# A change to a kernel

A Trainium2 kernel in raw Bass. Each change is traced through the code before it is run; then its result is given, and at the end why.

## The inputs

From the reference program:

~~~python
D_MODEL = 2048
BATCH = 1
SEQ = 256
DEPTH = 2
CHUNK = 64
EPS = 1e-6
RET_HEADS = 8
RET_DK = 128
RET_DV = 128
RET_QK_WIDTH = RET_HEADS * RET_DK
RET_WIDTH = RET_HEADS * RET_DV
LRU_WIDTH = D_MODEL // 2
LRU_BLOCKS = 8
LRU_BW = LRU_WIDTH // LRU_BLOCKS
CONV_WIDTH = 4
LRU_C = 8.0
HYB_IN = 2 * RET_QK_WIDTH + 2 * RET_WIDTH + 2 * LRU_WIDTH
HYB_OUT = RET_WIDTH + LRU_WIDTH
ROPE_BASE = 10000.0
ATT_HEADS = 32
ATT_KV = 4
ATT_GROUP = ATT_HEADS // ATT_KV
ATT_HD = 64
ATT_QKV = (ATT_HEADS + 2 * ATT_KV) * ATT_HD
WINDOW = 128
WIN_CHUNKS = WINDOW // CHUNK
FF = 4 * D_MODEL
N_EVEN = (DEPTH + 1) // 2
N_ODD = DEPTH // 2
kernel_name = 'hybrid_retention_rglru_swa_sink_trunk'
_drawn_inputs = setup_inputs
def setup_inputs(seed: int = 0) -> dict:
    key = jax.random.key(seed)
    ks = jax.random.split(key, 20)
    f32 = jnp.float32
    nrm = lambda k, shape, scale: jax.random.normal(k, shape, f32) * scale
    u = jax.random.uniform(ks[10], (N_EVEN, LRU_WIDTH), f32, 0.9, 0.999)
    a0 = u ** (1.0 / LRU_C)
    lam = jnp.log(a0) - jnp.log1p(-a0)
    return {
        'x': nrm(ks[0], (BATCH, SEQ, D_MODEL), 1.0),
        'norm_mix_w': 1.0 + nrm(ks[1], (DEPTH, D_MODEL), 0.02),
        'norm_mlp_w': 1.0 + nrm(ks[2], (DEPTH, D_MODEL), 0.02),
        'final_norm_w': 1.0 + nrm(ks[3], (D_MODEL,), 0.02),
        'hyb_w_in': nrm(ks[4], (N_EVEN, D_MODEL, HYB_IN), D_MODEL ** -0.5),
        'ret_norm_w': 1.0 + nrm(ks[5], (N_EVEN, RET_WIDTH), 0.02),
        'lru_conv_w': nrm(ks[6], (N_EVEN, CONV_WIDTH, LRU_WIDTH), CONV_WIDTH ** -0.5),
        'lru_conv_b': nrm(ks[7], (N_EVEN, LRU_WIDTH), 0.01),
        'lru_w_a': nrm(ks[8], (N_EVEN, LRU_BLOCKS, LRU_BW, LRU_BW), LRU_BW ** -0.5),
        'lru_b_a': nrm(ks[9], (N_EVEN, LRU_WIDTH), 0.01),
        'lru_w_x': nrm(ks[11], (N_EVEN, LRU_BLOCKS, LRU_BW, LRU_BW), LRU_BW ** -0.5),
        'lru_b_x': nrm(ks[12], (N_EVEN, LRU_WIDTH), 0.01),
        'lru_lambda': lam,
        'hyb_w_out': nrm(ks[13], (N_EVEN, HYB_OUT, D_MODEL), HYB_OUT ** -0.5),
        'attn_w_qkv': nrm(ks[14], (N_ODD, D_MODEL, ATT_QKV), D_MODEL ** -0.5),
        'attn_sinks': nrm(ks[15], (N_ODD, ATT_HEADS), 0.5),
        'attn_w_out': nrm(ks[16], (N_ODD, ATT_HEADS * ATT_HD, D_MODEL), (ATT_HEADS * ATT_HD) ** -0.5),
        'mlp_w_up': nrm(ks[17], (DEPTH, D_MODEL, FF), D_MODEL ** -0.5),
        'mlp_w_down': nrm(ks[18], (DEPTH, FF, D_MODEL), FF ** -0.5),
    }
def setup_inputs(seed=0):
    import zlib
    import numpy as np
    out = dict(_drawn_inputs(seed))
    spreads = {}
    factors = {'norm_mix_w': 2.779,
     'final_norm_w': 8.704,
     'ret_norm_w': 6.304,
     'lru_conv_b': 3.024,
     'lru_b_a': 64.0,
     'lru_b_x': 64.0,
     'attn_sinks': 64.0,
     'norm_mlp_w': 8.0}
    for name, (base, spread) in spreads.items():
        noise = np.random.default_rng([zlib.crc32(name.encode()), seed]).standard_normal(out[name].shape)
        drawn = base * np.exp(spread * noise) if base else spread * noise
        out[name] = __import__('jax').numpy.asarray(drawn.astype(out[name].dtype))
    for name, factor in factors.items():
        out[name] = (out[name] * factor).astype(out[name].dtype)
    return out
~~~

## The kernel

This version passes the check below. Parts that the changes do not touch are left out, as marked.

~~~python
from contextlib import ExitStack
import numpy as np
import concourse.bass as bass
from concourse import mybir
from concourse.alu_op_type import AluOpType as ALU
ACT = mybir.ActivationFunctionType
F32 = mybir.dt.float32
F32R = mybir.dt.float32r
AX_X = mybir.AxisListType.X
P = 128
QUAD = 32
QUADRANTS = P // QUAD
D_MODEL = 2048
SEQ = 256
TT = SEQ // P
KT = D_MODEL // P
NB = 512
COLS = D_MODEL // NB
FF = 4 * D_MODEL
CHUNKS = FF // D_MODEL
CHUNK = 64
# ... lines 22 to 25 left out
LRU_BLOCKS = 8
LG = LRU_BLOCKS // 2
# ... lines 28 to 32 left out
KV = 4
# ... lines 34 to 38 left out
HALVES = 8
RING = 4
AHEAD = 4
MIX_IN = [("xb", 0), ("gate", 0), ("q", 0), ("k", 0), ("v", 0), ("g", 0),
          ("xb", 1), ("gate", 1), ("q", 1), ("k", 1), ("v", 1), ("g", 1)]
MIX_COL = {"q": 0, "k": 2, "v": 4, "g": 6, "xb": 8, "gate": 10}
RESIDUAL = [("res", j) for j in range(COLS)]
def mlp_blocks(last_kind):
    blocks = []
    for c in range(CHUNKS):
        blocks += [("up", j) for j in range(COLS)]
        blocks += [(last_kind if c == CHUNKS - 1 else "down", j) for j in range(COLS)]
    return blocks
BLOCKS = (MIX_IN + RESIDUAL + mlp_blocks("res")
          + [("kv", 0)] + [("aq", g) for g in range(KV)] + RESIDUAL + mlp_blocks("fin"))
NBLK = len(BLOCKS)
MIX_OUT0 = len(MIX_IN)
MLP0 = MIX_OUT0 + COLS
QKV0 = MLP0 + 2 * CHUNKS * COLS
ATT_OUT0 = QKV0 + 1 + KV
MLP1 = ATT_OUT0 + COLS
PERIOD = 2 * COLS
NORM_OF = [0] * MIX_OUT0 + [None] * COLS + [1] * 32 + [2] * (1 + KV) + [None] * COLS + [3] * 32
BY_ACT = {"xb", "gate", "q", "k", "v", "g", "kv", "aq", "up"}
TURNED = {"xb", "gate", "q", "k", "g", "kv", "aq", "up", "res"}
BY_QUADRANT = {"up", "res"}
# ... lines 65 to 88 stand in the diff
        out.append(out[-1] + (each if kind in kinds else 0))
    return out
INIT_HALVES = 2 * COLS
N_EVAC_ACT = total(BY_ACT, TT)
# ... lines 93 to 100 stand in the diff
    def __init__(self, b, i=None):
        self.b, self.i = b, i
    def plus(self, start, per):
        return start if self.i is None else self.i * per + start
    def halves(self, n):
        return self.plus(self.b * HALVES + n, PERIOD * HALVES)
    def count(self, table, at, more=0):
        x = self.b + at
        per = table[x + PERIOD] - table[x] if self.i is not None else 0
        return self.plus(table[x] + more, per)
def run_slots(engine, body):
    def line(first, last):
        for b in range(first, last):
            body(Slot(b))
    line(0, MLP0 + 1)
    with engine.Fori(0, CHUNKS - 1) as i:
        for b in range(MLP0 + 1, MLP0 + 1 + PERIOD):
            body(Slot(b, i))
    line(MLP0 + 1 + PERIOD * (CHUNKS - 1), MLP1 + 1)
    with engine.Fori(0, CHUNKS - 1) as i:
        for b in range(MLP1 + 1, MLP1 + 1 + PERIOD):
            body(Slot(b, i))
    line(MLP1 + 1 + PERIOD * (CHUNKS - 1), NBLK + 1)
def row_groups(b):
    return [0, 2, 3, 1] if MIX_OUT0 <= b < MIX_OUT0 + COLS else [0, 1, 2, 3]
# ... lines 126 to 136 left out
def build(nc, t):
    ctx = ExitStack()
    with ctx:
# ... lines 140 to 152 left out
        turn = sb("turn", [P, TT, NB])
# ... lines 154 to 162 left out
        soft = sb("soft", [P, 8, LRU_BLOCKS])
        AREA = 12300
        area = sb("area", [P, AREA])
        place = {"at": 0}
        def take(*shape):
            n = int(np.prod(shape))
            at = place["at"]
            place["at"] = at + n
            assert place["at"] <= AREA, (place["at"], AREA)
            v = area[:, at:at + n]
# ... lines 173 to 197 left out
        place["at"] = 0
        kk_t = take(KV, SEQ)
        qq_t = take(PAIRS, SEQ)
        v_att = take(TT, KV * HD)
        v_even = take(2, KV * HD)
        probs = take(TT, GROUP, P)
        probs_t = take(TT, GROUP, P)
        sink = take(KV, GROUP)
# ... lines 206 to 225 left out
        half_used = sem("half_used")
        evac_act = sem("evac_act")
        evac_dve = sem("evac_dve")
        squared = sem("squared")
# ... lines 230 to 232 left out
        turned_hi = sem("turned_hi")
        turned_out = sem("turned_out")
# ... lines 235 to 258 left out
        lru_lo = sem("lru_lo")
# ... lines 260 to 286 left out
        def next_norm(b):
            return {MIX_OUT0: 1, MLP0: 2, ATT_OUT0: 3, MLP1: 4}[
                max(s for s in (MIX_OUT0, MLP0, ATT_OUT0, MLP1) if s <= b)]
        def stationary(b):
            from_b = (MIX_OUT0 <= b < MLP0 or ATT_OUT0 <= b < MLP1
                      or BLOCKS[b][0] == "down" or (b >= MLP0 and BLOCKS[b][0] in ("res", "fin")))
            return (b_hi, b_lo) if from_b else (a_hi, a_lo)
        def target(b):
            kind, j = BLOCKS[b]
            if kind == "up":
                return b_hi, b_lo, COLS * j, None
            if kind == "g":
                return b_hi, b_lo, HG * j, V_RET + HG * j
            return a_hi, a_lo, COLS * j, V_NORM[next_norm(b)] + COLS * j
        block = ctx.enter_context(nc.Block())
        @block.sync
        def _(sp):
            x_dram = t["x"].rearrange("a (t p) d -> p (a t) d", p=P)
            sp.dma_start(ident[:, :], t["ident"]).then_inc(ident_loaded, 16)
            def load_x(j):
                sp.dma_start(x[:, :, j * NB:(j + 1) * NB], x_dram[:, :, j * NB:(j + 1) * NB]).then_inc(x_loaded[j], 16)
            def load(slot, view):
                for q in range(UNITS):
                    b, k = piece(slot.b, 2 * q)
                    if slot.b == 0:
                        load_x(q)
                    else:
                        sp.wait_ge(lo_ready, slot.halves(2 * q + 2 - HALVES))
                    sp.dma_start(raw[:, q], view(row_groups(b)[k // 2], b - slot.b)).then_inc(raw_loaded[q], 16)
            def units(w):
                return w.rearrange("(g k p) (c n) -> c g p k n", p=P, k=KT // UNITS, n=NB)
            w_in = units(t["hyb_w_in"][0])
            for b, (kind, j) in enumerate(MIX_IN):
# ... lines 320 to 347 stand in the diff
                sp.wait_ge(y0_ready, j + 1)
                sp.wait_ge(y1_ready, j + 1)
                sp.dma_start(y_dram[:, :, j * NB:(j + 1) * NB], x[:, :, j * NB:(j + 1) * NB]).then_inc(stored, 16)
            sp.wait_ge(stored, 16 * COLS)
        @block.gpsimd
        def _(pool):
            nc.gpsimd.memset(xb_t[:, :, 0:TAPS - 1], 0.0).then_inc(zeroed, 1)
            rows = [("norm_mlp_w", 0, KT), ("norm_mix_w", 1, 2 * KT), ("norm_mlp_w", 1, 3 * KT)]
            for name, layer, r0 in rows:
                pool.dma_start(vec_rows[r0:r0 + KT, 0, :],
                               t[name][layer].rearrange("(k p) -> k p", p=P)).then_inc(vecs_loaded, 16)
            for name, r0, n in (("ret_norm_w", 0, 8), ("lru_conv_w", 8, 32), ("lru_conv_b", 40, 8),
                                ("lru_b_a", 48, 8), ("lru_b_x", 56, 8), ("lru_lambda", 64, 8)):
                src = t[name][0]
                src = src.rearrange("w (k p) -> (w k) p", p=P) if name == "lru_conv_w" else \
                    src.rearrange("(k p) -> k p", p=P)
                pool.dma_start(vec_rows[r0:r0 + n, 1, :], src).then_inc(vecs_loaded, 16)
            pool.dma_start(rope[:, :, :], t["rope"].rearrange("(t p) d -> p t d", p=P)).then_inc(rope_loaded, 16)
            def load_gate_w(half):
                for m, name in enumerate(("lru_w_a", "lru_w_x")):
                    pool.dma_start(gate_w[:, m], t[name][0, half * LG:(half + 1) * LG].rearrange(
                        "n c d -> c n d")).then_inc(gate_w_loaded, 16)
            def load_decay(half):
                pool.dma_start(decay[:, :, :], t["decay"][half * HG:(half + 1) * HG].rearrange(
                    "h p j -> p h j")).then_inc(decay_loaded, 16)
# ... lines 373 to 380 left out
            for n in range(LRU_BLOCKS):
# ... lines 382 to 386 left out
                pool.wait_ge(turned_out, INIT_HALVES + N_TURNED[1 + 6 * (n // LG) + 1])
# ... lines 388 to 395 left out
            pool.wait_ge(turned_out, INIT_HALVES + N_TURNED[MIX_OUT0])
# ... lines 397 to 400 left out
        def _(act):
            def cut_hi(slot, n):
                d, h = divmod(n, HALVES)
                if slot.b * HALVES + n >= NBLK * HALVES:
                    return
                if h % 2 == 0:
                    act.wait_ge(raw_loaded[h // 2], slot.plus(16 * (slot.b + d + 1), 16 * PERIOD))
                if slot.b * HALVES + n >= RING:
                    act.wait_ge(half_used, slot.halves(n - RING + 1))
                nc.scalar.activation(w_hi[:, h % RING], raw[:, h // 2, 2 * (h % 2):2 * (h % 2) + 2, :],
                                     ACT.Copy).then_inc(hi_ready, 1)
            def turned_parts(hi, kt, scale, n_turned, n_banks, by_quadrant=False):
                act.wait_ge(turned, n_turned)
                src = (turn if by_quadrant else bank)[:, n_banks, :].rearrange("p (k s) -> p k s", k=2)
                if scale is None:
                    nc.scalar.activation(hi[:, kt:kt + 2, :], src, ACT.Copy).then_inc(turned_hi, 1)
                else:
                    nc.scalar.activation(hi[:, kt, :], src[:, 0, :], ACT.Copy, scale=vec(scale))
                    nc.scalar.activation(hi[:, kt + 1, :], src[:, 1, :], ACT.Copy,
                                         scale=vec(scale + 1)).then_inc(turned_hi, 1)
            def square_sums(norm, j):
                for tt in range(TT):
                    if (norm, j, tt) != (0, 0, 0):
                        act.wait_ge(summed, TT * (COLS * norm + j) + tt)
                    nc.scalar.activation(junk[:, :], x[:, tt, j * NB:(j + 1) * NB], ACT.Square,
                                         accum_out=sums[:, norm, tt, j:j + 1]).then_inc(summed, 1)
            def root(norm):
                act.wait_ge(ms_ready, norm + 1)
# ... lines 429 to 435 stand in the diff
                    src = acc[:, b % 2, tt, :]
                    s = rinv[:, norm, tt:tt + 1]
                    if kind == "g":
                        nc.scalar.activation(sig_g[:, tt, :], src, ACT.Sigmoid, scale=s).then_inc(sig_g_done, 1)
                    if kind == "v":
                        ins = nc.scalar.activation(v_tok[:, tt, :], src, ACT.Copy, scale=s)
                    elif kind == "kv":
                        nc.scalar.activation(v_att[:, tt, :], src[:, KV * HD:], ACT.Copy, scale=s)
                        ins = nc.scalar.activation(
                            stage[:, tt, :].rearrange("p (g two d) -> p g two d", g=KV, two=2),
                            src[:, 0:KV * HD].rearrange("p (g d) -> p g d", g=KV).unsqueeze(2)
                            .broadcast_to([P, KV, 2, HD]), ACT.Copy, scale=s)
                    else:
                        ins = nc.scalar.activation(stage[:, tt, :], src, ACT.Relu if kind == "up" else ACT.Copy, scale=s)
                    ins.then_inc(evac_act, 1)
                if kind == "up":
                    for tt in range(TT):
                        act.wait_ge(evac_act, slot.count(N_EVAC_ACT, -1, tt + 1))
                        nc.scalar.activation(stage[:, tt, :], stage[:, tt, :], ACT.Square).then_inc(squared, 1)
            def lru(n, step):
                if step == 5:
                    act.wait_ge(gates_done, n + 1)
                    act.wait_ge(soft_ready, 1)
                    for m, col in enumerate((V_BA, V_BX)):
                        nc.scalar.activation(ri[:, m, :], bank[:, 3, m * SEQ:(m + 1) * SEQ], ACT.Sigmoid,
# ... lines 461 to 464 left out
                    act.wait_ge(sig_done, 2 * n + 1)
                    nc.scalar.activation(a_lru[:, :], ri[:, 0, :], ACT.Exp,
                                         scale=soft[:, 6, n:n + 1]).then_inc(a_done, 1)
                    nc.scalar.activation(th[:, :], ri[:, 0, :], ACT.Tanh,
                                         scale=soft[:, 7, n:n + 1]).then_inc(th_done, 1)
                if step == 7:
                    act.wait_ge(th_safe, n + 1)
                    nc.scalar.activation(th[:, :], th[:, :], ACT.Sqrt).then_inc(root_done, 1)
                if step == 9:
                    act.wait_ge(lru_done, n + 1)
                    nc.scalar.activation(b_hi[:, 8 + n, :], h_lru[:, :], ACT.Copy).then_inc(lru_hi, 1)
            def retention(half, k):
                if k == 4:
                    act.wait_ge(ret_out, half + 1)
                    for tt in range(TT):
                        nc.scalar.activation(o_tok[:, tt, :], bank[:, tt, :], ACT.Copy).then_inc(ret_evac, 1)
                if k == 6:
                    act.wait_ge(ret_ms_ready, half + 1)
                    nc.scalar.activation(ret_ms[:, :], ret_ms[:, :], ACT.Sqrt).then_inc(ret_rms_ready, 1)
            def attention(g, k):
                for tt in range(TT) if k == 3 else ():
                    n = TT * g + tt
                    act.wait_ge(max_done, n + 1)
                    for h in range(GROUP):
                        s = bank[:, 2 - 2 * tt + h // PAIRS, P * (h % PAIRS):P * (h % PAIRS) + P]
# ... lines 490 to 496 stand in the diff
                                         ACT.Copy).then_inc(att_hi, 1)
            def post(slot, k):
                b = slot.b - 1
# ... lines 500 to 511 stand in the diff
                                     slot.count(N_TURNED, -1, INIT_HALVES + m + 1), m, kind in BY_QUADRANT)
                if k == 4 and kind == "res" and j == COLS - 1:
                    root(next_norm(b))
            act.dma_start(vec_rows[0:KT, 0, :],
                          t["norm_mix_w"][0].rearrange("(k p) -> k p", p=P)).then_inc(norm0_loaded, 16)
            act.wait_ge(vecs_ready, 1)
            def x_parts(j):
                for m in range(2):
                    turned_parts(a_hi, COLS * j + 2 * m, COLS * j + 2 * m, 2 * j + m + 1, 2 * (j % 2) + m)
            for j in range(2):
                x_parts(j)
                cut_hi(Slot(0), 2 * j)
                cut_hi(Slot(0), 2 * j + 1)
            def first_slot(k):
                if k in (0, 2):
                    x_parts(2 + k // 2)
                if 3 <= k < 3 + COLS:
                    square_sums(0, k - 3)
                if k == 7:
                    root(0)
            def body(slot):
                for k in range(HALVES):
                    post(slot, k)
                    b = slot.b
# ... lines 536 to 541 left out
                    if slot.i is None and b - 1 >= 0 and b - 1 < NBLK:
                        kind, j = BLOCKS[b - 1]
# ... lines 544 to 547 left out
                        if kind == "aq":
# ... lines 549 to 558 left out
        def _(dve):
# ... lines 560 to 564 left out
            def cut_lo(slot, n):
                h = n % HALVES
                if slot.b * HALVES + n >= NBLK * HALVES:
                    return
                dve.wait_ge(hi_ready, slot.halves(n + 1))
                nc.vector.tensor_tensor(w_lo[:, h % RING], raw[:, h // 2, 2 * (h % 2):2 * (h % 2) + 2, :],
                                        w_hi[:, h % RING].bitcast(F32), ALU.subtract).then_inc(lo_ready, 1)
            def turned_parts(hi, lo, kt, scale, n_split, n_banks, by_quadrant=False):
                dve.wait_ge(turned_hi, n_split)
                src = (turn if by_quadrant else bank)[:, n_banks, :].rearrange("p (k s) -> p k s", k=2)
                if scale is None:
                    nc.vector.tensor_tensor(lo[:, kt:kt + 2, :], src, hi[:, kt:kt + 2, :].bitcast(F32),
                                            ALU.subtract).then_inc(turned_out, 1)
                else:
# ... lines 579 to 582 left out
                    ins.then_inc(turned_out, 1)
# ... lines 584 to 612 left out
            def softplus():
                lam = vecs[:, V_LAM:V_LAM + LRU_BLOCKS]
# ... lines 615 to 630 left out
            def lru(n, step):
                xb = xb_t[:, n % LG, :]
                if step == 2:
                    link(nc.vector.tensor_scalar(xc[:, :], xb[:, 0:SEQ], vec(V_CONV + n), vec(V_CB + n),
                                                 ALU.mult, ALU.add))
                    for tap in range(1, TAPS):
                        ins = nc.vector.scalar_tensor_tensor(
                            xc[:, :], xb[:, tap:tap + SEQ], vec(V_CONV + LRU_BLOCKS * tap + n), xc[:, :],
# ... lines 639 to 657 left out
                if step == 9:
                    dve.wait_ge(lru_hi, n + 1)
                    nc.vector.tensor_tensor(b_lo[:, 8 + n, :], h_lru[:, :], b_hi[:, 8 + n, :].bitcast(F32),
                                            ALU.subtract).then_inc(lru_lo, 1)
# ... lines 662 to 680 left out
                                                 ALU.mult))
            def attention(g, k):
                def scores(tt):
                    return bank[:, 2 - 2 * tt:4 - 2 * tt, :].rearrange("p e (q s) -> p (e q) s", q=PAIRS)
                if k == 0:
                    if g > 0:
                        dve.wait_ge(att_lo, TT * g)
                    nc.vector.memset(scores(0)[0:CHUNK, :, 0:CHUNK], MASKED).then_inc(masked, 1)
                if k in (2, 3):
                    tt = k - 2
                    n = TT * g + tt
                    dve.wait_ge(scores_done, n + 1)
                    dve.wait_ge(late_loaded, 16)
                    link(nc.vector.tensor_reduce(mx[:, tt, :], scores(tt), AX_X, ALU.max))
                    by_e = sink[:, g, :].rearrange("p (q e) -> p e q", e=2)
                    m = mx[:, tt, :].rearrange("p (e q) -> p e q", e=2)
                    link(nc.vector.scalar_tensor_tensor(m, m, SCALE, by_e, ALU.mult, ALU.max))
                    nc.vector.tensor_tensor(den_s[:, tt, :].rearrange("p (e q) -> p e q", e=2), by_e, m, ALU.subtract)
                    nc.vector.tensor_scalar(neg_m[:, tt, :], mx[:, tt, :], -1.0, None,
                                            ALU.mult).then_inc(max_done, 1)
                for tt in range(TT) if k == 3 else ():
                    n = TT * g + tt
                    dve.wait_ge(exp_done, n + 1)
                    link(nc.vector.tensor_tensor(den_i[:, tt, :], den[:, tt, :], den_s[:, tt, :], ALU.add))
                    link(nc.vector.reciprocal(den_i[:, tt, :], den_i[:, tt, :]))
# ... lines 706 to 725 stand in the diff
                    dve.wait_ge(evac_dve, slot.count(N_EVAC_DVE, 0))
                src = stage if kind == "up" else x[:, :, j * NB:(j + 1) * NB]
                src = src.rearrange("p t (k f c) -> p t k f c", k=COLS, f=QUADRANTS)
                dst = turn.rearrange("p m (k t a c) -> p t (m k) a c", k=2, t=TT, a=QUADRANTS)
                done = sum(n for tick, n in at.items() if tick < k)
                for n in range(done, done + at[k]):
                    a, f = divmod(n, QUADRANTS)
                    ins = nc.vector.transpose(dst[f * QUAD:(f + 1) * QUAD, :, :, a, :],
                                              src[a * QUAD:(a + 1) * QUAD, :, :, f, :])
                if k == max(at):
                    ins.then_inc(turned, 2)
            def plain_target(kind, j):
                if kind == "xb":
                    return lambda m: xb_t[:, 2 * m:2 * m + 2, TAPS - 1:]
                tile = {"gate": gate_t, "q": q_t, "k": k_t, "kv": kk_t, "aq": qq_t}[kind]
                return lambda m: tile[:, 2 * m:2 * m + 2, :]
            def post(slot, k):
                b = slot.b - 1
# ... lines 744 to 756 stand in the diff
                        rotate()
                    if kind == "g":
                        for tt in range(TT):
                            dve.wait_ge(evac_act, slot.count(N_EVAC_ACT, -1, tt + 1))
                            link(nc.vector.tensor_tensor(turn[:, tt, :], stage[:, tt, :], sig_g[:, tt, :], ALU.mult))
                            nc.vector.tensor_tensor(turn[:, tt, :], turn[:, tt, :], o_tok[:, tt, :],
                                                    ALU.mult).then_inc(gated, 1)
                    if kind == "kv":
                        dve.wait_ge(evac_act, slot.count(N_EVAC_ACT, 0))
                        nc.vector.memset(v_even[0:CHUNK, 0, :], 0.0)
                        nc.vector.tensor_copy(v_even[CHUNK:P, 0, :], v_att[0:CHUNK, 0, :])
                        nc.vector.tensor_copy(v_even[0:CHUNK, 1, :], v_att[CHUNK:P, 0, :])
# ... lines 769 to 775 stand in the diff
                            turned_parts(hi, lo, kt + 2 * m, None if scale is None else scale + 2 * m,
                                         slot.count(N_SPLIT, -1, INIT_HALVES + m + 1), m, kind in BY_QUADRANT)
                        elif kind in PLAIN:
                            dve.wait_ge(turned, slot.count(N_TURNED, -1, INIT_HALVES + m + 1))
# ... lines 780 to 786 stand in the diff
                if k == 5 and kind == "res" and j == COLS - 1:
                    inverse(next_norm(b))
            dve.wait_ge(vecs_turned, 1)
            nc.vector.tensor_copy(vecs[:, 0:KT], bank[:, 3, 0:KT]).then_inc(vecs_ready, 1)
            dve.wait_ge(vecs_ready, 1)
            def x_parts(j):
                for m in range(2):
                    turned_parts(a_hi, a_lo, COLS * j + 2 * m, COLS * j + 2 * m, 2 * j + m + 1, 2 * (j % 2) + m)
            for j in range(2):
                x_parts(j)
                cut_lo(Slot(0), 2 * j)
                cut_lo(Slot(0), 2 * j + 1)
            def first_slot(k):
                if k in (0, 2):
                    x_parts(2 + k // 2)
                if k == 5:
                    dve.wait_ge(vecs_turned, 2)
                    nc.vector.tensor_copy(vecs[:, KT:136], bank[:, 2, KT:136]).then_inc(vecs_ready, 1)
                if k == 7:
                    mean_square(0, TT * COLS)
            def body(slot):
                for k in range(HALVES):
                    post(slot, k)
                    b = slot.b
                    if slot.i is None and b == 0:
# ... lines 812 to 818 left out
                    if slot.i is None and b - 1 >= 0 and b - 1 < NBLK:
                        kind, j = BLOCKS[b - 1]
# ... lines 821 to 824 left out
                        if kind == "aq":
# ... lines 826 to 837 left out
        def _(pe):
            def products(slot, k):
                b, h = piece(slot.b, k)
                hi, lo = stationary(b)
                pe.wait_ge(lo_ready, slot.halves(k + 1))
                for e in range(2):
                    kt = 4 * row_groups(b)[h // 2] + 2 * (h % 2) + e
                    wh, wl = w_hi[:, k % RING, e, :], w_lo[:, k % RING, e, :]
                    first, last = h == 0 and e == 0, h == HALVES - 1 and e == 1
                    for tt in range(TT):
                        xh, xl = (s[:, kt, tt * P:(tt + 1) * P] for s in (hi, lo))
                        a = acc[:, b % 2, tt, :]
                        nc.tensor.matmul(a, xh, wh, start=first, stop=False)
                        nc.tensor.matmul(a, xh, wl, start=False, stop=False)
                        ins = nc.tensor.matmul(a, xl, wh, start=False, stop=last)
                ins.then_inc(half_used, 1)
# ... lines 854 to 862 left out
            def post(slot):
                b = slot.b - 1
                kind, j = BLOCKS[b]
                if kind not in TURNED - BY_QUADRANT:
                    return
                if kind in FROM_STAGE:
                    pe.wait_ge(evac_act, slot.count(N_EVAC_ACT, 0))
# ... lines 870 to 877 left out
                if kind == "aq" and j > 0:
                    pe.wait_ge(att_lo, TT * j)
                pe.wait_ge(turned_out, slot.count(N_TURNED, -1, INIT_HALVES))
                turn_block(src, 0)
            def lru_gates(n):
# ... lines 883 to 886 left out
                if n >= LG - 1:
                    pe.wait_ge(ret_decayed, HG * (1 if n < LRU_BLOCKS - 1 else 2))
# ... lines 889 to 891 left out
            def ret_score(half, h):
                if h == 0:
                    pe.wait_ge(turned_out, INIT_HALVES + N_TURNED[4 + 6 * half])
# ... lines 895 to 901 left out
            def ret_value(half, h):
                if h == 0:
                    pe.wait_ge(evac_act, N_EVAC_ACT[5 + 6 * half])
# ... lines 905 to 912 left out
            def retention(half, k):
                for what, h in {1: [(ret_score, 0), (ret_score, 1)],
                                2: [(ret_value, 0), (ret_score, 2), (ret_value, 1), (ret_score, 3)],
                                3: [(ret_value, 2), (ret_value, 3)]}.get(k, []):
                    what(half, h)
            def att_scores(g, tt):
                if tt == 0:
# ... lines 920 to 922 left out
                    pe.wait_ge(turned_out, INIT_HALVES + N_TURNED[QKV0 + 2 + g])
                for q in range(PAIRS):
                    for e in range(2):
                        for n in (2 * tt, 2 * tt + 1):
                            first = max(n - 1, 0) * CHUNK
                            width = (n + 1) * CHUNK - first
                            rows = slice(e * HD, (e + 1) * HD)
                            ins = nc.tensor.matmul(
                                bank[(n % 2) * CHUNK:(n % 2 + 1) * CHUNK, 2 - 2 * tt + e,
                                     (q + 1) * P - width:(q + 1) * P],
                                qq_t[rows, q, n * CHUNK:(n + 1) * CHUNK],
                                kk_t[rows, g, first:first + width], start=True, stop=True)
                ins.then_inc(scores_done, 1)
            def att_turn(g, tt):
                pe.wait_ge(probs_ready, TT * g + tt + 1)
                for h in range(GROUP):
                    ins = nc.tensor.transpose(
                        bank[:, 2 - 2 * tt + h // PAIRS, P * (h % PAIRS):P * (h % PAIRS) + P],
                        probs[:, tt, h, :], ident[:, :])
                ins.then_inc(probs_turned, 1)
            def att_value(g, tt):
                pe.wait_ge(values_ready, 1)
                pe.wait_ge(probs_t_ready, TT * g + tt + 1)
                o = bank[:, 2 - 2 * tt, :].rearrange("p (q s) -> p q s", q=PAIRS)
                for n in (2 * tt, 2 * tt + 1):
                    v = v_att[:, tt, :] if n % 2 else v_even[:, n // 2, :]
                    qs = slice((n % 2) * CHUNK, (n % 2 + 1) * CHUNK)
                    for e in range(2):
                        ins = nc.tensor.matmul(
                            o[e * HD:(e + 1) * HD, :, qs], v[:, g * HD:(g + 1) * HD],
# ... lines 953 to 962 stand in the diff
            nc.tensor.transpose(bank[:, 3, 0:KT], vec_rows[0:KT, 0, :], ident[0:KT, 0:KT]).then_inc(vecs_turned, 1)
            for j in range(2):
                pe.wait_ge(x_loaded[j], 16)
                if j == 1:
                    pe.wait_ge(vecs_ready, 1)
                turn_block(x[:, :, j * NB:(j + 1) * NB], 2 * j)
            def body(slot):
                b = slot.b
                if b == NBLK:
                    return
                if b >= 2:
                    if BLOCKS[b - 2][0] in BY_ACT:
                        pe.wait_ge(evac_act, slot.count(N_EVAC_ACT, -1))
                    else:
                        pe.wait_ge(evac_dve, slot.count(N_EVAC_DVE, -1))
                if b in STATIONARY_STARTS:
                    pe.wait_ge(turned_out, slot.count(N_TURNED, -1, INIT_HALVES))
# ... lines 980 to 994 stand in the diff
                        pe.wait_ge(vecs_loaded, 144)
                        pe.wait_ge(turned_out, INIT_HALVES)
                        nc.tensor.transpose(bank[:, 2, 0:4 * KT], vec_rows[0:4 * KT, 0, :], ident[0:4 * KT, 0:4 * KT])
                        nc.tensor.transpose(bank[:, 2, 4 * KT:136], vec_rows[0:72, 1, :],
                                            ident[0:72, 0:72]).then_inc(vecs_turned, 1)
                    if b == 0 and k in (1, 3):
                        j = 2 + k // 2
                        pe.wait_ge(x_loaded[j], 16)
                        pe.wait_ge(turned_out, 2 * (j - 1))
# ... lines 1004 to 1010 stand in the diff
                                retention(j, k)
                            if b in LRU_IN_SLOT and k == 4:
                                lru_gates(LRU_IN_SLOT[b])
                            if kind == "aq":
                                attention(j, k)
            run_slots(pe, body)
_INS = ["x", "norm_mix_w", "norm_mlp_w", "final_norm_w", "hyb_w_in", "ret_norm_w", "lru_conv_w", "lru_conv_b",
        "lru_w_a", "lru_b_a", "lru_w_x", "lru_b_x", "lru_lambda", "hyb_w_out", "attn_w_qkv", "attn_sinks",
        "attn_w_out", "mlp_w_up", "mlp_w_down"]
def kernel(**inputs):
    import concourse.bacc as _bacc
    from concourse.bass_utils import run_bass_kernel_spmd as _run
    nc = _bacc.Bacc("TRN2", target_bir_lowering=False, num_devices=1)
    given = {name: np.ascontiguousarray(inputs[name]) for name in _INS}
    given |= {"ident": np.eye(P, dtype=np.float32), "rope": rope_table(), "decay": decay_table()}
    tensors, arrays = {}, {}
    for name, a in given.items():
        arrays[f"in_{name}"] = a
        tensors[name] = nc.dram_tensor(f"in_{name}", a.shape, mybir.dt.from_np(a.dtype), kind="ExternalInput").ap()
    tensors["out"] = nc.dram_tensor("out_y", (1, SEQ, D_MODEL), F32, kind="ExternalOutput").ap()
    build(nc, tensors)
    r = _run(nc, [arrays], core_ids=[0])
    return r.results[0]["out_y"]
~~~

## The check

Each version is built for the chip and then run in the instruction-level simulator with its race detector on. The run must end, and the outputs must be finite and agree with the reference within bounds. A version can fail by a data race, a semaphore race, a deadlock, NaN or inf, wrong values, a read of memory that it has not written, or a refusal by the build. The simulator fills memory that was never written with NaN and refuses most reads of bytes that still belong to an earlier tile.

## Change 1, to the kernel above

~~~diff
--- before.py
+++ after.py
@@ -65,24 +65,27 @@
 SPLIT = {"g", "up", "res"}
 PLAIN = TURNED - SPLIT
 FROM_STAGE = {"xb", "gate", "kv", "aq"}
-TURN_AT = {"aq": 0, "q": 3, "k": 3, "g": 4, "xb": 2, "gate": 2, "kv": 2}
+TURN_AT = {"aq": 0, "q": 4, "k": 4, "g": 4, "xb": 2, "gate": 2, "kv": 2}
 QUADRANTS_AT = {"up": {1: 4, 2: 6, 3: 6}, "res": {1: 4, 2: 6, 3: 6}}
 STATIONARY_STARTS = ({MIX_OUT0, MLP0, QKV0, ATT_OUT0, MLP1}
                      | {m + PERIOD * c + COLS for m in (MLP0, MLP1) for c in range(CHUNKS)})
-DOWN0 = {m + PERIOD * c + COLS for m in (MLP0, MLP1) for c in range(CHUNKS - 1)}
-WOVEN = ([(0, k) for k in range(6)] + [(1, k) for k in range(6)]
-         + [(0, 6), (0, 7), (1, 6), (1, 7)])
+WOVEN = ({MIX_OUT0, QKV0, ATT_OUT0}
+         | {m + COLS * n for m in (MLP0, MLP1) for n in range(2 * CHUNKS)})
+WOVEN_ORDER = ([(0, k) for k in range(6)] + [(1, 0), (1, 1), (0, 6), (0, 7)]
+               + [(1, k) for k in range(2, 8)])
 def piece(b, k):
     for first in (b, b - 1):
-        if first in DOWN0:
-            d, h = WOVEN[HALVES * (b - first) + k]
+        if first in WOVEN:
+            d, h = WOVEN_ORDER[HALVES * (b - first) + k]
             return first + d, h
     return b, k
+def late(b):
+    return 2 if b in WOVEN else 0
 LRU_IN_SLOT = {2: 0, 3: 1, 4: 2, 5: 3, 8: 4, 9: 5, 10: 6, 11: 7}
+LRU_BEFORE = {2: 4, 4: 6, 5: 8}
 def lru_steps(b, k):
     return [(LRU_IN_SLOT[b - d], d * HALVES + k) for d in (1, 0) if b - d in LRU_IN_SLOT]
-def att_late(g):
-    return int(g < KV - 1)
+ATT_LATE = 1
 def total(kinds, each):
     out = [0]
     for kind, _ in BLOCKS:
@@ -93,8 +96,8 @@
 N_EVAC_DVE = total({"res", "down", "fin"}, TT)
 N_TURNED = total(TURNED, 2)
 N_SPLIT = total(SPLIT, 2)
-def out_at(kind):
-    return (max(QUADRANTS_AT[kind]) if kind in BY_QUADRANT else TURN_AT[kind]) + 1
+def out_at(kind, b):
+    return (max(QUADRANTS_AT[kind]) if kind in BY_QUADRANT else TURN_AT[kind]) + 1 + late(b)
 N_SQUARED = total({"up"}, TT)
 N_SUMS = total({"res", "fin"}, TT)
 class Slot:
@@ -320,28 +323,29 @@
                 load(Slot(b), lambda g, d: w_in[MIX_COL[kind] + j, g])
             w_out = units(t["hyb_w_out"][0])
             for j in range(COLS):
-                load(Slot(MIX_OUT0 + j), lambda g, d: w_out[j, g])
+                load(Slot(MIX_OUT0 + j), lambda g, d: w_out[j + d, g])
             def load_mlp(layer, first):
                 up = units(t["mlp_w_up"][layer])
                 down = t["mlp_w_down"][layer].rearrange(
                     "(c g k p) (j n) -> c j g p k n", p=P, k=KT // UNITS, g=UNITS, n=NB)
                 with sp.Fori(0, CHUNKS - 1) as c:
                     for j in range(COLS):
-                        load(Slot(first + j, c), lambda g, d: up[c * COLS + j, g])
+                        load(Slot(first + j, c), lambda g, d: up[c * COLS + j + d, g])
                     for j in range(COLS):
                         load(Slot(first + COLS + j, c), lambda g, d: down[c, j + d, g])
                 c = CHUNKS - 1
                 for j in range(COLS):
-                    load(Slot(first + PERIOD * c + j), lambda g, d: up[c * COLS + j, g])
+                    load(Slot(first + PERIOD * c + j), lambda g, d: up[c * COLS + j + d, g])
                 for j in range(COLS):
-                    load(Slot(first + PERIOD * c + COLS + j), lambda g, d: down[c, j, g])
+                    load(Slot(first + PERIOD * c + COLS + j), lambda g, d: down[c, j + d, g])
             load_mlp(0, MLP0)
             w_qkv = units(t["attn_w_qkv"][0])
-            for n, c in enumerate([KV] + list(range(KV))):
-                load(Slot(QKV0 + n), lambda g, d: w_qkv[c, g])
+            qkv = [KV] + list(range(KV))
+            for n in range(len(qkv)):
+                load(Slot(QKV0 + n), lambda g, d: w_qkv[qkv[n + d], g])
             w_att = units(t["attn_w_out"][0])
             for j in range(COLS):
-                load(Slot(ATT_OUT0 + j), lambda g, d: w_att[j, g])
+                load(Slot(ATT_OUT0 + j), lambda g, d: w_att[j + d, g])
             load_mlp(1, MLP1)
             y_dram = t["out"].rearrange("a (t p) d -> p (a t) d", p=P)
             for j in range(COLS):
@@ -429,7 +433,7 @@
                 nc.scalar.activation(rms[:, norm, :], ms[:, norm, :], ACT.Sqrt).then_inc(rms_ready, 1)
             def leave(slot, kind, j):
                 b = slot.b - 1
-                act.wait_ge(half_used, slot.halves(0))
+                act.wait_ge(half_used, slot.halves(late(b)))
                 norm = NORM_OF[b]
                 act.wait_ge(rinv_ready, norm + 1)
                 for tt in range(TT):
@@ -490,7 +494,7 @@
                         nc.scalar.activation(probs[:, tt, h, :], s, ACT.Exp, scale=SCALE,
                                              bias=neg_m[:, tt, h:h + 1], accum_out=den[:, tt, h:h + 1])
                     nc.scalar.activation(den_s[:, tt, :], den_s[:, tt, :], ACT.Exp).then_inc(exp_done, 1)
-                for tt in range(TT) if k == 6 + att_late(g) else ():
+                for tt in range(TT) if k == 6 + ATT_LATE else ():
                     act.wait_ge(att_done, TT * g + tt + 1)
                     nc.scalar.activation(b_hi[:, PAIRS * g:PAIRS * (g + 1), tt * P:(tt + 1) * P],
                                          bank[:, 2 - 2 * tt, :].rearrange("p (q s) -> p q s", q=PAIRS),
@@ -500,12 +504,12 @@
                 if b < 0:
                     return
                 kind, j = BLOCKS[b]
-                if k == 0 and kind in BY_ACT:
+                if k == late(b) and kind in BY_ACT:
                     leave(slot, kind, j)
-                if k == 1 and kind in ("res", "fin"):
+                if k == 1 + late(b) and kind in ("res", "fin"):
                     act.wait_ge(evac_dve, slot.count(N_EVAC_DVE, 0))
                     square_sums(next_norm(b), j)
-                if kind in SPLIT and k == out_at(kind):
+                if kind in SPLIT and k == out_at(kind, b):
                     hi, _, kt, scale = target(b)
                     for m in range(2):
                         turned_parts(hi, kt + 2 * m, None if scale is None else scale + 2 * m,
@@ -706,20 +710,22 @@
                     nc.vector.tensor_tensor(probs[:, tt], probs[:, tt],
                                             den_i[:, tt, :].unsqueeze(2).broadcast_to([P, GROUP, P]),
                                             ALU.mult).then_inc(probs_ready, 1)
-                for tt in range(TT) if k == 4 + att_late(g) else ():
+                for tt in range(TT) if k == 4 + ATT_LATE else ():
                     n = TT * g + tt
                     dve.wait_ge(probs_turned, n + 1)
                     nc.vector.tensor_copy(probs_t[:, tt], scores(tt)).then_inc(probs_t_ready, 1)
-                for tt in range(TT) if k == 6 + att_late(g) else ():
+                for tt in range(TT) if k == 6 + ATT_LATE else ():
                     dve.wait_ge(att_hi, TT * g + tt + 1)
                     to = slice(PAIRS * g, PAIRS * (g + 1)), slice(tt * P, (tt + 1) * P)
                     nc.vector.tensor_tensor(b_lo[:, to[0], to[1]],
                                             bank[:, 2 - 2 * tt, :].rearrange("p (q s) -> p q s", q=PAIRS),
                                             b_hi[:, to[0], to[1]].bitcast(F32), ALU.subtract).then_inc(att_lo, 1)
             def turn_quadrants(slot, k, kind, j):
-                at = QUADRANTS_AT[kind]
+                at = {tick + late(slot.b - 1): n for tick, n in QUADRANTS_AT[kind].items()}
                 if k not in at:
                     return
+                if k == min(at):
+                    dve.wait_ge(turned_out, slot.count(N_TURNED, -1, INIT_HALVES))
                 if k == min(at) and kind == "up":
                     dve.wait_ge(squared, slot.count(N_SQUARED, 0))
                 if k == min(at) and kind == "res":
@@ -744,13 +750,12 @@
                 if b < 0:
                     return
                 kind, j = BLOCKS[b]
-                late = 6 if b in DOWN0 else 0
-                if k == late and kind in ("res", "down", "fin"):
-                    dve.wait_ge(half_used, slot.halves(late))
+                if k == late(b) and kind in ("res", "down", "fin"):
+                    dve.wait_ge(half_used, slot.halves(late(b)))
                     for tt in range(TT):
                         xs = x[:, tt, j * NB:(j + 1) * NB]
                         nc.vector.tensor_tensor(xs, xs, acc[:, b % 2, tt, :], ALU.add).then_inc(evac_dve, 1)
-                if k == 1:
+                if k == 1 + late(b):
                     if kind in "qk":
                         dve.wait_ge(rope_loaded, 16)
                         dve.wait_ge(evac_act, slot.count(N_EVAC_ACT, 0))
@@ -769,7 +774,7 @@
                         nc.vector.tensor_copy(v_even[CHUNK:P, 1, :], v_att[0:CHUNK, 1, :]).then_inc(values_ready, 1)
                 if kind in BY_QUADRANT:
                     turn_quadrants(slot, k, kind, j)
-                if kind in TURNED and k == out_at(kind):
+                if kind in TURNED and k == out_at(kind, b):
                     for m in range(2):
                         if kind in SPLIT:
                             hi, lo, kt, scale = target(b)
@@ -780,7 +785,7 @@
                             nc.vector.tensor_copy(plain_target(kind, j)(m),
                                                   bank[:, m, :].rearrange("p (k s) -> p k s", k=2)
                                                   ).then_inc(turned_out, 1)
-                if k == 3 and kind == "fin" and j < COLS - 1:
+                if k == 3 + late(b) and kind == "fin" and j < COLS - 1:
                     weigh(j)
                 if k == 3 and kind == "res" and j == COLS - 1:
                     mean_square(next_norm(b), slot.count(N_SUMS, 0, TT * COLS))
@@ -953,10 +958,9 @@
                             probs_t[:, tt, PAIRS * e:PAIRS * (e + 1), qs], start=True, stop=True)
                 ins.then_inc(att_done, 1)
             def attention(g, k):
-                late = att_late(g)
                 for what, tt in {1: [(att_scores, 0)], 2: [(att_scores, 1)],
-                                 4 + late: [(att_turn, 0), (att_turn, 1)],
-                                 5 + late: [(att_value, 0), (att_value, 1)]}.get(k, []):
+                                 4 + ATT_LATE: [(att_turn, 0), (att_turn, 1)],
+                                 5 + ATT_LATE: [(att_value, 0), (att_value, 1)]}.get(k, []):
                     what(g, tt)
             pe.wait_ge(ident_loaded, 16)
             pe.wait_ge(norm0_loaded, 16)
@@ -980,15 +984,18 @@
                 for k in range(HALVES):
                     if b == 0:
                         pe.wait_ge(turned_out, k + 1)
-                    if b == MIX_OUT0 and k in (2, 5):
-                        pe.wait_ge(lru_lo, LRU_BLOCKS - 1 + k // 5)
+                    if b == MIX_OUT0 and k in LRU_BEFORE:
+                        pe.wait_ge(lru_lo, LRU_BEFORE[k])
                     if b == ATT_OUT0 and k == 0:
                         pe.wait_ge(att_lo, TT * (KV - 1))
-                    if b == ATT_OUT0 and k == HALVES - 2:
+                    if b - 1 == ATT_OUT0 and k == 0:
                         pe.wait_ge(att_lo, TT * KV)
-                    if b in STATIONARY_STARTS - DOWN0 and k == HALVES - 2:
-                        pe.wait_ge(turned_out, slot.count(N_TURNED, 0, INIT_HALVES))
-                    if b - 1 in DOWN0 and k == HALVES - 4:
+                    if b in WOVEN and k == HALVES - 2:
+                        if BLOCKS[b - 1][0] in BY_ACT:
+                            pe.wait_ge(evac_act, slot.count(N_EVAC_ACT, 0))
+                        else:
+                            pe.wait_ge(evac_dve, slot.count(N_EVAC_DVE, 0))
+                    if b - 1 in STATIONARY_STARTS and k == 0:
                         pe.wait_ge(turned_out, slot.count(N_TURNED, -1, INIT_HALVES))
                     products(slot, k)
                     if b == 0 and k == 5:
@@ -1004,7 +1011,7 @@
                         turn_block(x[:, :, j * NB:(j + 1) * NB], 2 * (j % 2))
                     if b > 0:
                         kind, j = BLOCKS[b - 1]
-                        if k == TURN_AT.get(kind):
+                        if kind in TURN_AT and k == TURN_AT[kind] + late(b - 1):
                             post(slot)
                         if slot.i is None:
                             if kind == "v":
~~~

### Trace

1. Hunks in order.
- Tables: `TURN_AT` for q and k goes from 3 to 4; `DOWN0` gives way to a larger `WOVEN`; a new `WOVEN_ORDER`; `late(b)`; `LRU_BEFORE`; `ATT_LATE`.
- `out_at(kind, b)` adds `late(b)`.
- SP: the views take `j + d` (or `qkv[n + d]`).
- ACT: `leave` waits `halves(late(b))`; `att_hi` moves; post ticks shift.
- DVE: `probs_t` and `att_lo` ticks; `turn_quadrants` shifts and gains a `turned_out` wait; x adds, the tick-1 group, `out_at` and `weigh` shift.
- PE: attention ticks; waits on `lru_lo`, `att_lo`, evacuation and `turned_out`; the tick of `post`.

2. Numbers. MIX_OUT0=12, MLP0=16, QKV0=48, ATT_OUT0=53, MLP1=57, NBLK=89. WOVEN is {12,48,53}, 16,20,..,44 and 57,61,..,85. No two members are adjacent, so `piece` is unambiguous. For first=f, slot f runs f's halves 0..5, then f+1's halves 0,1; slot f+1 runs f's 6,7, then f+1's 2..7. All 16 occur once.

3. Do the weights match? `load` calls `piece(b, 2q)`. Slot 12, q=3 gives (13,0), d=1, `w_out[1, 0]`. Slot 13, q=0 gives (12,6), d=-1, `w_out[0, g]` with `row_groups(12)[3]`=1. PE uses `kt = 4 * row_groups(b)[h // 2]...` with the same piece. QKV: slot 48, q=3 takes qkv[1]=0 and slot 49, q=0 takes qkv[0]=4. The last slot of each group has d=0, so no index leaves its range. Raw units and ring places go by position, so the reordering leaves their waits exact.

4. Loops: slots 17..24 run three times. Slots 17, 20, 21 and 24 are woven; adding 8 gives 25, 28, 29, 32, woven alike. The last trip's slot 24 stands for 40, woven, and the straight line resumes at 41 with piece first=40. In the second loop 58..65 behaves the same against 57, 61, 65.

5. Could the early halves of f+1 overwrite f-1's product in `acc[:, (f+1)%2]`? Before k=6, PE waits for `count(N_EVAC_ACT, 0)` or `count(N_EVAC_DVE, 0)`, table entry f, which includes f-1. Slot 20: block 19 is up, so the ACT table. Slot 24: block 23 is down, so the DVE table, step 8 per trip; entries 24, 32, 40 rise by 8. f-1 is not woven and leaves at tick 0, so the wait can be met.

6. Is block f read before it is complete? `act.wait_ge(half_used, slot.halves(late(b)))` in slot f+1 is 8(f+1)+2, past f's halves 6 and 7. The DVE add uses the same number. PE meanwhile writes the other `acc` banks. Slot f+2 waits for f's evacuation before reusing them. The start flag falls on each group's h=0, e=0, and each group has its own bank; by the Trainium skill's PSUM page a start clears only the bank it writes, so interleaving two groups is sound.

7. Stationary operands. Slot 20 waits `N_TURNED[19]`, blocks through 18, giving kt 0..11 for halves 0..5; block 21's first halves need kt 0..3. kt 12..15 comes from block 19, needed at slot 21 k=0, where `count(N_TURNED, -1)` is entry 20, including 19. Slot 17 in trips 1 and 2 makes the same wait with entry 16 + 8i, already met. Slots 16, 48 and 57 follow the same pattern for `a_hi`, `a_lo`.

8. Slot 12 uses groups 0,2,3,1: k=2,3 need lru 0..3, k=4 needs 4,5, k=5 needs 6,7. The waits are 4, 6 and 8 on `lru_lo`. Lru 7 reaches step 9 at slot 12 tick 1, and PE needs it at tick 5, so no circle. Group 1 is gate half 1 (block 11), out at slot 12 tick 5, and PE waits for entry 12 at slot 13 k=0.

9. Attention: g=3 now runs turn, value and split at ticks 5, 6, 7 of slot 53, as the other groups do. Slot 53 reads kt 0..11, covered by `att_lo` 6; kt 12..15 is read at slot 54 k=0, covered by `att_lo` 8. Slot 54's residual turn is on DVE and SBUF, so banks 0..3 are not taken over.

10. kv (block 48): ACT leaves at slot 49 tick 2, DVE builds `v_even` at tick 3 after `evac_act` entry 49, PE turns at 4, DVE copies at 5. aq0 overwrites `stage` at slot 50 tick 0 only after half_used 400, after PE's tick-4 transposes; PE matmuls and transposes complete in program order by the Trainium skill's TensorE page.

11. Late up block 16: leave and squares at tick 2, quadrant counts 4, 6, 6 at ticks 3, 4, 5, out at 6. `done` sums the shifted keys, 0, 4, 10, total 16. Block 17 rewrites `stage` at slot 18 tick 0; ACT has met `turned` at tick 6, after the transposes, so that overwrite is ordered.

12. Semaphore race on `turned`, raised by PE and DVE? Block 11 is PE's, block 12 DVE's. The new wait is `turned_out` entry 12, posted after block 11's turn. In the other direction (47 then 48), `post` on PE waits `count(N_TURNED, -1, INIT_HALVES)`. The increments are ordered both ways. The new DVE wait names increments DVE issued in earlier ticks, so it can be met.

13. Can engines circle? The constants RING=4 and AHEAD=4 suggest cuts run four halves ahead; the body lines are left out. Of the slot's products, the late evacuations of ACT and DVE at tick 2 need only 0 and 1; the waits that this change adds on PE name work of an earlier tick or slot. No cycle appears.

14. q and k at tick 4: banks 0,1, read by DVE at 5; the gates in the same tick use bank 3. `ret_score` waits `N_TURNED[4+6*half]`, past both outputs, and retention begins a slot later. Rotate's lines are left out; its tick is unchanged.

15. Residual: block 12 adds x at tick 2, squares at 3 after `evac_dve`. Root and mean_square belong to j=3 blocks 15, 47, 56, never woven. `weigh(0)` moves to tick 5 of slot 86, later than ACT's squares at 3; its body is left out. WAR on `b_hi`: block 24 writes at slot 25 tick 6, while readers 20..23 end in slot 23.

16. `late` is now a function and both local variables of that name are removed in the printed code; no new buffer is added. The riskiest access is the product of f+1 into `acc` at k=6, closed by the evacuation wait of step 5. No fault was found, so the forecast is a pass, with hidden rotate and weigh lines as the remaining doubt.

Verdict before the run: it passes the check (chance of passing: 86 in 100).

### Result

The version passed the check. It also gave the right result on a Trainium2 chip.

## Why change 1 passed

A near version failed with a data race:

~~~text
RaceCondition: Single-core race (core 0)
WRITE(turn) without proper synchronization with prior op READ(turn) which is DVE instruction #463, but this WRITE is only synchronized with DVE instructions through #461.
Prior Instruction I-4118 : DVE TensorTensor wait:S[turned_hi]>=R[DVE_tmp_4115] out=[dt.float32r@b_lo_set:[[4096, 128], [1, 512]]] in=[dt.float32@turn_set:[[1024, 128], [1, 512]], dt.float32@b_hi_set:[[4096, 128], [1, 512]]] op=AluOpType.subtract  update:S[turned_out]++1
Current Instruction I-4138 : DVE StreamTranspose wait:S[squared]>=R[DVE_tmp_4135] out=[dt.float32@turn_set:[[1024, 32], [128, 2], [256, 4], [1, 32]]] in=[dt.float32@stage_set:[[1024, 32], [128, 8], [1, 32]]] 
~~~

From that version to this one (the hunks that bear on the fault; 2 others are left out):

~~~diff
--- before.py
+++ after.py
@@ -724,4 +725,6 @@
                 if k not in at:
                     return
+                if k == min(at):
+                    dve.wait_ge(turned_out, slot.count(N_TURNED, -1, INIT_HALVES))
                 if k == min(at) and kind == "up":
                     dve.wait_ge(squared, slot.count(N_SQUARED, 0))
~~~

The riskiest place is `turn`, which consecutive `up` blocks share. Block 16 is now late: DVE reads `turn` in `turned_parts` at tick 6 of slot 17. Block 17 is not late, so its transposes rewrite `turn` at tick 1 of slot 18. ACT's `squared` wait orders `stage`, not that read. The near version's message fits: prior TensorTensor #463 reads `turn` into `b_lo`, and StreamTranspose I-4138 waits only on `squared`, with DVE ordered through #461. Blocks 16 and 17 are the likely pair, since no block is named.

The added `dve.wait_ge(turned_out, slot.count(N_TURNED, -1, INIT_HALVES))` covers blocks through 16 at slot 18, both subtracts included.

In the old kernel the read came at tick 4. Likely the chain `lo_ready`, `half_used`, `hi_ready` through the next slot's tick 0 ordered it. The `cut_lo` calls in the body are left out, so this is inferred from `RING = 4` and `AHEAD = 4`; a read at tick 6 falls outside that chain.

The deciding rule is in the message: program order between two Vector engine instructions does not count as synchronization. The products into `acc` stay ordered by the evacuation waits before k=6.

The trace in hindsight. The forecast was right. Step 5 carried it, with step 6 for the late evacuation; both recount correctly. The gap lies in steps 11 and 12: step 11 follows the overwrite of `stage` but not that of `turn`, and step 12 treats the new wait only as ordering for the semaphore `turned`, not as the guard of the buffer. Step 13 rested on left-out cut lines, and steps 14 and 15 on left-out rotate and weigh bodies. The result settles those doubts for this version.

To carry over. When a reader of a shared buffer moves to a later tick while the next writer keeps its early tick, recount which semaphore wait still covers the read, even when both run on the Vector engine.
